# A change to a kernel

A Trainium2 kernel in Tile. Each change is traced through the code before it is run; then its result is given, and at the end why.

## The inputs

From the reference program:

~~~python
D_MODEL = 1024
BATCH = 1
SEQ = 256
DEPTH = 2
HEAD_DIM = 64
MOBA_HEADS = 8
SB_HEADS = 8
MOBA_WIDTH = MOBA_HEADS * HEAD_DIM
SB_WIDTH = SB_HEADS * HEAD_DIM
ATTN_IN = 3 * (MOBA_WIDTH + SB_WIDTH)
ATTN_OUT = MOBA_WIDTH + SB_WIDTH
MOBA_BLOCK = 256
MOBA_TOPK = 3
MOBA_Q_CHUNK = 32
SB_Q_BLOCK = 128
ROPE_THETA = 500000.0
ROPE_DIMS = HEAD_DIM // 4
GDN_HEADS = 8
GDN_HEAD_DIM = 128
GDN_WIDTH = GDN_HEADS * GDN_HEAD_DIM
GDN_IN = 4 * GDN_WIDTH + 2 * GDN_HEADS
GDN_CONV = 4
GDN_CHUNK = 64
FFN_HIDDEN = -(-8 * D_MODEL // (3 * 256)) * 256
N_EVEN = (DEPTH + 1) // 2
N_ODD = DEPTH // 2
EPS = 1e-6
CTX_LEN = 256
GRID_W = 64
D_FF = 2816
N_MOD = 9
D_MIX = 1024
F_GROUPS = 4
F_GROUP_DIM = 64
F_W = F_GROUPS * F_GROUP_DIM
CONV_HEADS = 4
CONV_HEAD_DIM = 64
CONV_W = CONV_HEADS * CONV_HEAD_DIM
CONV_K = 3
MLA_HEADS = 8
QK_NOPE = 64
QK_ROPE = 32
V_DIM = 64
Q_LORA = 384
KV_LORA = 256
MLA_OUT = MLA_HEADS * V_DIM
ROPE_BASE = 10000.0
AXIS_ROPE = QK_ROPE // 2
Q_BLOCK = 128
def setup_inputs(seed=0):
    out = dict(first_inputs(seed))
    for name, value in second_inputs(seed + 1).items():
        if name != "x":
            out[name + "_2"] = value
    return out
def setup_inputs(seed=0):
    import zlib
    import numpy as np
    out = dict(_drawn_inputs(seed))
    spreads = {}
    factors = {'norm_mix_g': 2.749,
     'gdn_norm_g': 4.95,
     'ctx_2': 3.817,
     'ffn1_norm_2': 8.0,
     'mix_norm_2': 5.676,
     'q_norm_2': 38.927,
     'kv_norm_2': 41.057,
     'ffn2_norm_2': 42.153,
     'final_norm_2': 8.129}
    for name, (base, spread) in spreads.items():
        noise = np.random.default_rng([zlib.crc32(name.encode()), seed]).standard_normal(out[name].shape)
        drawn = base * np.exp(spread * noise) if base else spread * noise
        out[name] = jnp.asarray(drawn.astype(out[name].dtype))
    for name, factor in factors.items():
        out[name] = (out[name] * factor).astype(out[name].dtype)
    return out
~~~

## The kernel

This version passes the check below. Parts that the changes do not touch are left out, as marked.

~~~python
import math
from contextlib import ExitStack
import numpy as np
import concourse.bass as bass
import concourse.tile as tile
from concourse import mybir
F32 = mybir.dt.float32
F32R = mybir.dt.float32r
I32 = mybir.dt.int32
AF = mybir.ActivationFunctionType
OP = mybir.AluOpType
AX = mybir.AxisListType
T = 256
D = 1024
KT = D // 128
FT = 2816 // 128
EPS = 1e-6
MODS_IN, MODS_OUT = 10, 10
THIRDS = [(0, 8), (8, 15), (15, 22)]
UNIT = 1024
# ... lines 21 to 24 left out
def _mods(name, l, ch):
    return [("mod", (name, l, ch, kt), [(name, l, kt * 128, ch * 1024, 1024)]) for kt in range(KT)]
def _cols(key, name, l, c0, w=128, kts=KT):
    return ("mat", key, [(name, l, kt * 128, c0, w) for kt in range(kts)])
def _rows(key, name, l, m, k0, k1):
    return ("mat", key, [(name, l, k * 128, m * 128, 128) for k in range(k0, k1)])
def _spread(units, mods, every):
    out, mods = mods[:3], mods[3:]
    for i, u in enumerate(units):
        out.append(u)
# ... lines 35 to 47 stand in the diff
    u = []
    for t, (j0, j1) in enumerate(THIRDS):
        for j in range(j0, j1):
            u.append(_cols((key, "g", j), win, l, j * 128))
            u.append(_cols((key, "u", j), win, l, 2816 + j * 128))
        for m in range(KT):
            u.append(_rows((key, "o", t, m), wout, l, m, j0, j1))
    return u
def _mix_units(l):
    w = "w_in_2"
    u = [_cols(("kv", l, j), w, l, 1408 + j * 128) for j in range(2)]
    u.append(_cols(("kr", l), "w_kr", l, 0))
# ... lines 60 to 69 stand in the diff
    return u
def plan():
    def A(l, *chs):
# ... lines 73 to 79 stand in the diff
        for m in range(4):
            q.append(_cols(("q" + s, m), a, 0, base + m * 128))
# ... lines 82 to 88 stand in the diff
            q.append(("mat", ("ao", s, m), [("attn_w_out", 0, (4 * s + k) * 128, (m + i) * 128, 128)
                                            for i in range(2) for k in range(4)]))
    u += _spread(q, A(0, 4, 5), 1)
    u += _evenly(_ffn_units(("f", 0), "ffn_w_in", "ffn_w_out", 0), A(1, 0, 1), MODS_IN, MODS_OUT)
    g = "gdn_w_in"
    q = [("mat", ("ab",), [("gdn_ab", None, kt * 128, 0, 128) for kt in range(KT)])]
    for h in range(8):
# ... lines 96 to 109 stand in the diff
WIDTH = [sum(b[4] for b in x[2]) for x in PLAN]
OFFS = np.concatenate([[0], np.cumsum([w * 128 for w in WIDTH])]).tolist()
WTOTAL = OFFS[-1]
def pack_weights(inp):
    arr = dict(inp)
    g = inp["gdn_w_in"][0]
    ab = np.zeros((D, 128), np.float32)
# ... lines 117 to 130 left out
    for (kind, key, blocks), w, o in zip(PLAN, WIDTH, OFFS):
        v = out[o:o + 128 * w].reshape(128, w)
        c = 0
        for name, l, r0, c0, cw in blocks:
# ... lines 135 to 140 left out
COLS = {}
# ... lines 142 to 174 left out
def constants():
# ... lines 176 to 190 left out
    st = np.where(p[:, None] < p[None, :], 0.0, NEG)
# ... lines 192 to 221 left out
    for g in range(2):
        s = slice(64 * g, 64 * g + 64)
# ... lines 224 to 227 left out
    row, col = (n // 64).astype(f), (n % 64).astype(f)
    inv = f(1.0) / (f(10000.0) ** (np.arange(0, 16, 2, dtype=f) / f(16.0)))
    ang = np.stack([row[:, None] * inv, col[:, None] * inv], 1).astype(f)
    ang = ang[:, np.array([0, 0, 1, 1]), :].reshape(256, 32).T
# ... lines 232 to 254 stand in the diff
    RAW, RAWM, SPL = 6, 3, 5
    LOOK, LOOKS = 12, 3
    def __init__(self, tc, es, a):
        self.tc, self.nc, self.a = tc, tc.nc, a
        def pool(name, bufs=1, **k):
            return es.enter_context(tc.tile_pool(name=name, bufs=bufs, **k))
        self.cp = pool("const")
        self.xp = pool("x")
        self.rp = pool("raw", self.RAW)
        self.rm = pool("rawm", self.RAWM)
        self.sp = pool("spl", self.SPL)
        self.np_ = pool("norm")
        self.sm = pool("small", 8)
        self.pp = pool("psum", space=bass.MemoryType.PSUM)
        self.pos = self.pd = self.ps = 0
        self.raw, self.spl = {}, {}
        self.mod = {}
# ... lines 272 to 276 left out
    def phase(self, name):
        if self.pes is not None:
            self.pes.close()
        self.pes = ExitStack()
        if name:
            self.tags = PHASES[name]
            self.wp = self.pes.enter_context(self.tc.tile_pool(name=name, bufs=1, reuse_waits="tile"))
# ... lines 284 to 286 left out
    def t(self, tag, n=None, dt=F32):
        pool, (c, b) = (self.ep, self.early[tag]) if tag in self.early else (self.wp, self.tags[tag])
        return pool.tile([128, n or c], dt, name=self.named(tag), tag=tag, bufs=b)
    def col(self, n):
        return self.sm.tile([128, n], F32, name=self.named("s"), tag="s")
# ... lines 292 to 297 left out
    def mm(self):
        return self.psum("mm", 3)
    def ax(self):
        return self.psum("ax", 3)
    def pump(self):
# ... lines 303 to 309 stand in the diff
            self.pd += 1
        ahead, i = 0, self.pos
        while i < self.pd and ahead < self.LOOKS:
            if PLAN[i][0] == "mat":
                ahead += 1
                if i >= self.ps:
                    n = WIDTH[i]
                    r = self.raw.pop(i)
                    h = self.sp.tile([128, UNIT], F32R, name=f"h{i}", tag="wh")
                    lo = self.sp.tile([128, UNIT], F32R, name=f"l{i}", tag="wl")
                    nc.scalar.copy(h[:, :n], r[:, :n])
                    nc.vector.tensor_tensor(lo[:, :n], r[:, :n], h[:, :n].bitcast(F32), op=OP.subtract)
                    self.spl[i] = Unit(h, lo)
                    self.ps = i + 1
            i += 1
    def get(self, key):
        self.flush()
        i = self.pos
        assert PLAN[i][1] == key, (PLAN[i][1], key)
# ... lines 329 to 336 stand in the diff
            self.pos += 1
    def mm3(self, out, u, j, ah, al, start, stop, w=128):
        nc = self.nc
        wh, wl = u.hi[:, j * w:j * w + w], u.lo[:, j * w:j * w + w]
        nc.tensor.matmul(out, wh, ah, start=start, stop=False)
        nc.tensor.matmul(out, wh, al, start=False, stop=False)
        nc.tensor.matmul(out, wl, ah, start=False, stop=stop)
    def mmt(self, out, ah, al, u, j, start, stop, w=512):
        nc = self.nc
        wh, wl = u.hi[:, j * w:j * w + w], u.lo[:, j * w:j * w + w]
        nc.tensor.matmul(out, ah, wh, start=start, stop=False)
        nc.tensor.matmul(out, ah, wl, start=False, stop=False)
        nc.tensor.matmul(out, al, wh, start=False, stop=stop)
    def gemm(self, u, h, c0, c1, p=None):
        p = self.mm()[:, :c1 - c0] if p is None else p
        k = len(h)
        for j, (ah, al) in enumerate(h):
            self.mm3(p, u, j, ah[:, c0:c1], al[:, c0:c1], j == 0, j == k - 1)
        return p
    def lead(self, units, h, c0, c1):
        ps = [(self.ax if i % 2 else self.mm)()[:, :c1 - c0] for i in range(len(units))]
        k = len(h)
        for j, (ah, al) in enumerate(h):
            for u, p in zip(units, ps):
                self.mm3(p, u, j, ah[:, c0:c1], al[:, c0:c1], j == 0, j == k - 1)
        return ps
    def pair(self, tag, n):
        if n <= T:
            t = self.t(tag, 512, F32R)
            return t[:, :n], t[:, T:T + n]
        return self.t(tag, 512, F32R)[:, :n], self.t(tag, 512, F32R)[:, :n]
    def split(self, src, hi, lo):
        self.nc.scalar.copy(hi, src)
        self.nc.vector.tensor_tensor(lo, src, hi.bitcast(F32), op=OP.subtract)
        return hi, lo
# ... lines 372 to 381 left out
    def act(self, out, src, func, **k):
        self.table(LOG_SET if func in (AF.Exp, AF.Ln) else SILU_SET)
        i = self.nc.scalar.activation(out, src, func, **k)
        self.after(i, self.table_load)
        self.table_users.append(i)
    def mod_unit(self, key, r, acc):
        self.settle()
        name, l, ch, kt = key
        s0, ns = (0, 1) if name == "ada_w" else (1, 2)
        if kt == 0:
            if acc:
                self.macc = [self.t("macc") for _ in range(ns)]
            else:
                self.pmod = self.psum("md", 1)
        if not acc:
            self.mod_rows(self.pmod, self.cond[:, kt, :], r, kt == 0, kt == KT - 1)
            if kt == KT - 1:
# ... lines 399 to 414 stand in the diff
                                  start=start, stop=stop)
    def settle(self):
        if self.unsettled is not None:
            key, s0, acc = self.unsettled
            self.unsettled = None
            p = self.psum("md", 1)
            for s, a in enumerate(acc):
                self.mod_rows(p, self.pick[:, s0 + s, :], a, s == 0, s == len(acc) - 1)
            self.mod_end(key, p)
    def mod_end(self, key, p):
        nc = self.nc
        name, l, ch, _ = key
# ... lines 427 to 432 left out
        ns = 1 if name == "ada_w" else 2
        t = self.keep(8 * ns, f"mod_{name}_{l}_{ch}")
        o, _ = COLS["ada_b" if ns == 1 else "b_mod_2"]
# ... lines 436 to 443 left out
        self.mod[name, l, ch] = t
    def gain(self, name, l, gname, ch):
        t = self.mod[name, l, ch]
        o = COLS[gname][0] + 8 * l
        ns = 1 if name == "ada_w" else 2
        r = self.keep(8 * ns, f"gain_{name}_{l}_{ch}")
        for s in range(ns):
            self.nc.vector.scalar_tensor_tensor(r[:, 8 * s:8 * s + 8], t[:, 8 * s:8 * s + 8], 1.0,
                                                self.cols[:, o:o + 8], op0=OP.add, op1=OP.mult)
        return r
    def rsq(self, ss, inv, eps=EPS):
        nc = self.nc
        r, y, a = self.nrm("r", T, 3), self.nrm("y", T, 2), self.nrm("a", T, 2)
        self.act(y, ss, AF.Ln, scale=inv, bias=self.eps[eps])
        self.act(y, y, AF.Exp, scale=-0.5)
        nc.scalar.activation(r, y, AF.Copy, scale=-0.5 * inv)
        nc.vector.tensor_tensor(a, y, y, op=OP.mult)
        nc.vector.scalar_tensor_tensor(a, ss, eps / inv, a, op0=OP.add, op1=OP.mult)
        nc.vector.scalar_tensor_tensor(r, a, -3.0 / inv, r, op0=OP.add, op1=OP.mult)
        return r
    def stats(self, total=KT, gains=None):
        return {"gains": gains, "acc": None, "first": {}, "n": {}, "total": total, "p": {}}
    def push(self, st, src, c0, c1):
# ... lines 467 to 469 left out
        if st["gains"] is not None:
            o = st["gains"] + st["n"].get(0, 0)
            nc.scalar.activation(s[:, T:], src[:, :T], AF.Square, scale=self.cols[:, o:o + 1])
            c0, c1 = 0, 2 * T
# ... lines 474 to 483 left out
            e.tensor_tensor(a, st["first"][c0 // T][:, c] if n == 2 else a, s[:, c], op=OP.add)
        if n == tot:
            for g in range(c0 // T, c1 // T):
                p = st["p"][g] = (self.ax() if g else self.psum("nm", 1))[:, :T]
                cg = slice(g * T, g * T + T)
                if tot > 1:
                    a = st["acc"] if tot > 2 else st["first"][g]
                    nc.tensor.matmul(p, self.ones, a[:, cg], start=True, stop=False)
                nc.tensor.matmul(p, self.ones, s[:, cg], start=tot == 1, stop=True)
    def enter(self, st, ns, A, B, lead):
        if callable(st):
            return st(lead)
        h = [self.pair("h", ns * T) for _ in range(KT)]
        rs = [self.rsq(st["p"][s], 1.0 / D) for s in range(ns)]
        for s in range(ns):
# ... lines 499 to 504 stand in the diff
        for k in range(KT):
            t = self.t("t")
            a, b = A[:, 8 * s + k:8 * s + k + 1], B[:, 8 * s + k:8 * s + k + 1]
            nc.vector.scalar_tensor_tensor(t, self.x[k][:, c], a, r, op0=OP.mult, op1=OP.mult)
            nc.scalar.activation(h[k][0][:, c], t, AF.Identity, bias=b)
            nc.vector.scalar_tensor_tensor(h[k][1][:, c], t, b, h[k][0][:, c].bitcast(F32),
                                           op0=OP.add, op1=OP.subtract)
    def resid(self, m, p, c0, c1, gate):
        for s in range(c0 // T, c1 // T):
            v = self.x[m][:, s * T:s * T + T]
            self.nc.vector.scalar_tensor_tensor(v, p[:, s * T - c0:s * T + T - c0],
                                                gate[:, 8 * s + m:8 * s + m + 1], v, op0=OP.mult, op1=OP.add)
# ... lines 517 to 524 stand in the diff
        if lead < KT:
            us = [self.get(units(m)) for m in range(lead, KT)]
            for s in range(ns):
                for m in range(lead, KT):
                    p = self.gemm(us[m - lead], src, s * T, s * T + T)
                    self.resid(m, p, s * T, s * T + T, gate())
                    self.push(st, self.x[m], s * T, s * T + T)
    def ffn(self, key, st, ns, A, B, gate, more, before_last=None):
# ... lines 533 to 540 stand in the diff
                hid[j] = self.pair("hid", n)
            self.split(s[:, :c1 - c0], hid[j][0][:, c0:c1], hid[j][1][:, c0:c1])
        def lead(h, s):
# ... lines 544 to 560 stand in the diff
                if before_last:
                    before_last()
            self.project_out(lambda m: (key, "o", t, m), [hid[j] for j in range(j0, j1)], ns, gate,
                             new if t == 2 else None, tail=t == 2)
        return new
    def rope_tables(self):
        nc = self.nc
        pi = self.sm.tile([128, T], I32, name="pos_i", tag="me", bufs=1)
        nc.scalar.dma_start(pi, bass.AP(tensor=self.a["pos"].tensor, offset=self.a["pos"].offset,
                                        ap=[[0, 128], [1, T]]))
        ang, kk, rr = self.t("u"), self.t("u"), self.t("u")
        nc.vector.tensor_copy(kk, pi)
        o = COLS["inv_freq"][0]
        nc.vector.tensor_scalar(ang, kk, self.cols[:, o:o + 1], None, op0=OP.mult)
        tab = self.t("tab")
        magic = 12582912.0
        c1, c2 = 6.28125, 0.0019350051879882812
        c3 = 2 * math.pi - c1 - c2
        for i, (sh, add) in enumerate(((0.25, math.pi / 2), (0.0, 0.0))):
            nc.vector.tensor_scalar(kk, ang, 1 / (2 * math.pi), sh, op0=OP.mult, op1=OP.add)
            nc.vector.tensor_scalar(kk, kk, magic, None, op0=OP.add)
            nc.vector.tensor_scalar(kk, kk, magic, None, op0=OP.subtract)
            nc.vector.scalar_tensor_tensor(rr, kk, -c1, ang, op0=OP.mult, op1=OP.add)
            nc.vector.scalar_tensor_tensor(rr, kk, -c2, rr, op0=OP.mult, op1=OP.add)
            nc.vector.scalar_tensor_tensor(rr, kk, -c3, rr, op0=OP.mult, op1=OP.add)
            if add:
                nc.vector.tensor_scalar(rr, rr, add, None, op0=OP.add)
            nc.vector.tensor_scalar(rr, rr, math.pi, -math.pi, op0=OP.min, op1=OP.max)
            self.act(tab[:, i * T:i * T + T], rr, AF.Sin)
        return tab[:, :T], tab[:, T:]
    def vproj(self, key, h):
        ps = [self.mm(), self.mm()]
        for g in range(4):
            u = self.get((key, g))
            for i in range(2):
                kt = 2 * g + i
                ah, al = h[kt]
                for tt in range(2):
                    s = slice(128 * tt, 128 * tt + 128)
                    self.mmt(ps[tt], ah[:, s], al[:, s], u, i, kt == 0, kt == KT - 1)
        out = []
        for tt in range(2):
            v = self.t("v")
            self.nc.scalar.copy(v, ps[tt])
            out.append(v)
# ... lines 606 to 613 stand in the diff
        o = self.ax()
        for a in range(2):
            r = o[64 * a:64 * a + 64, :]
            h = slice((2 * hp + a) * 64, (2 * hp + a) * 64 + 64)
            nc.tensor.matmul(r[:, 0:128], v[0][:, h], pt[:, a, 0:128], start=True, stop=True)
            nc.tensor.matmul(r[:, 128:256], v[0][:, h], pt[:, a, 128:256], start=True, stop=False)
            nc.tensor.matmul(r[:, 128:256], v[1][:, h], pt[:, a, 256:384], start=False, stop=True)
        return self.split(o[:, :T], *self.pair("og", T))
    def moba_proj(self, h):
        nc = self.nc
        cos, sin = self.rope
        qz, ks = [], []
        for m in range(4):
            pq = self.gemm(self.get(("qa", m)), h, 0, T)
            pk = self.gemm(self.get(("ka", m)), h, 0, T)
            for p, i in ((pq, 0), (pk, 1)):
# ... lines 630 to 636 stand in the diff
                    kk = self.x[m][:, T:]
                    nc.vector.tensor_tensor(kk, t, u, op=OP.add)
                    ks.append(kk)
# ... lines 640 to 645 stand in the diff
        mx, tot = self.col(na), self.col(na)
        nc.vector.tensor_reduce(mx, s, axis=AX.X, op=OP.max)
        nc.vector.tensor_scalar(mx, mx, -scale, None, op0=OP.mult)
        for a in range(na):
            self.act(P[:, a], s[:, a], AF.Exp, scale=scale, bias=mx[:, a:a + 1],
                                 accum_out=tot[:, a:a + 1])
        nc.vector.reciprocal(tot, tot)
        for a in range(na):
            nc.vector.tensor_scalar(P[:, a], P[:, a], tot[:, a:a + 1], None, op0=OP.mult)
    def moba_scores(self, qkv, hp):
        nc = self.nc
        qz, ks, v = qkv
        P = self.t("pz").rearrange("p (a k) -> p a k", a=2)
        for qt in range(2):
            n = 128 * (qt + 1)
            s = self.mm().rearrange("p (a k) -> p a k", a=2)[:, :, :n]
            for a in range(2):
                q0 = a * T + qt * 128
                nc.tensor.matmul(s[:, a], qz[hp][:, q0:q0 + 128], ks[hp][:, :n], start=True, stop=True)
            sm = self.t("sm").rearrange("p (a k) -> p a k", a=2)[:, :, :n]
# ... lines 666 to 669 left out
    def moba_values(self, qkv, hp, P):
        nc = self.nc
        pt = self.t("pt").rearrange("p (a k) -> p a k", a=2)
# ... lines 673 to 689 left out
    def sb_scores(self, qkv, hp):
# ... lines 691 to 698 left out
            nc.vector.scalar_tensor_tensor(z[:, a], s[:, :384], 0.125, self.c["m_sb"], op0=OP.mult, op1=OP.add)
        nc.scalar.activation(e, z, AF.Abs)
        self.act(e, e, AF.Exp, scale=-1.0)
        self.act(e, e, AF.Ln, bias=1.0)
        nc.vector.scalar_tensor_tensor(e, z, 0.0, e, op0=OP.max, op1=OP.add)
        return z, e
    def sb_weights(self, z, e):
        nc = self.nc
        tl = self.c["tril"]
        for a in range(2):
            c = self.ax()
            nc.tensor.matmul(c[:, 0:128], tl, e[:, a, 0:128], start=True, stop=True)
            nc.tensor.matmul(c[:, 128:256], tl, e[:, a, 128:256], start=True, stop=False)
            nc.tensor.matmul(c[:, 128:256], self.ones, e[:, a, 256:384], start=False, stop=True)
# ... lines 713 to 720 stand in the diff
            if i < 4:
                P[i] = self.moba_scores(qa, i)
            if i > 0:
                oa.append(self.moba_values(qa, i - 1, P[i - 1]))
# ... lines 725 to 763 left out
        for tt in range(2):
# ... lines 765 to 769 left out
        for tt in range(2):
            nc.tensor.matmul(c[:, 8 * tt:8 * tt + 8], self.c["trimid"], gb[:, 64 * tt:64 * tt + 8],
                             start=True, stop=True)
# ... lines 773 to 778 left out
        nc.scalar.activation(y, p, AF.Copy, scale=w[3])
# ... lines 780 to 807 left out
        at, lt = self.t("at"), self.t("lt")
        p = self.ax()
        nc.tensor.matmul(p[:, 0:128], self.bcol(hd), c["trimid"], start=True, stop=True)
        nc.tensor.matmul(p[:, 128:256], self.bcol(hd), c["upper"], start=True, stop=False)
        nc.tensor.matmul(p[:, 128:256], self.bcol(64 + hd), self.triu, start=False, stop=True)
        nc.tensor.matmul(p[:, 256:384], self.bcol(64 + hd), c["trimid"], start=True, stop=True)
# ... lines 814 to 822 left out
        for tt in range(2):
# ... lines 824 to 833 left out
        for tt in range(2):
            s = slice(128 * tt, 128 * tt + 128)
            nc.tensor.transpose(pv[:, s], v[:, s], self.ident)
        for tt in range(2):
# ... lines 838 to 890 left out
    def gdn_read(self, mats, dt):
        nc = self.nc
        G = range(len(mats) // 2)
        uv, out = {}, []
# ... lines 895 to 934 left out
    def gdn(self, st, A, B, gate):
# ... lines 936 to 987 left out
    def mix(self, l, st, A, B, gate, ns):
        nc, c = self.nc, self.c
        no = T * ns
        raw, us = {}, {}
        first = (("kv", l, 0), ("kv", l, 1), ("kr", l), ("ql", l, 0))
        def put(key, p, c0, c1):
            if key not in raw:
                raw[key] = self.t("raw")
            nc.scalar.copy(raw[key][:, c0:c1], p)
        def lead(h, s):
# ... lines 998 to 1007 stand in the diff
                cc = slice(s * T, s * T + T)
                st = self.stats(len(tiles))
                for t in tiles:
                    self.push(st, t, s * T, s * T + T)
                r = self.rsq(st["p"][s], 1.0 / (128 * len(tiles)))
                for j, t in enumerate(tiles):
                    nc.vector.scalar_tensor_tensor(t[:, cc], t[:, cc], self.cols[:, o + j:o + j + 1], r,
                                                   op0=OP.mult, op1=OP.mult)
        h = self.enter(st, 2, A, B, lead)
        for j in (1, 2):
            put(("ql", l, j), self.gemm(self.get(("ql", l, j)), h, 0, no), 0, no)
        kv = [raw["kv", l, j] for j in range(2)]
        ql = [raw["ql", l, j] for j in range(3)]
        kr = raw["kr", l]
        normed(kv, "kv_norm_2", 512)
# ... lines 1023 to 1041 stand in the diff
            ps = [self.mm() for _ in range(2)]
            for j in range(2):
                for kt in range(2):
                    self.mm3(ps[j], u, 2 * (i + j) + kt, kv[kt][0], kv[kt][1], kt == 0, kt == 1)
            for j in range(2):
# ... lines 1047 to 1055 stand in the diff
        src = [self.split(t[:, :no], *self.pair("h", no)) for t in o]
        new = self.stats()
        self.project_out(lambda m: ("mo", l, m), src, ns, gate, new)
        return new
    def fourier(self, l, h, ns):
        nc, c = self.nc, self.c
        no = T * ns
        us, out = [], []
        for j in range(2):
            p = self.gemm(self.get(("f", l, j)), h, 0, no)
# ... lines 1066 to 1069 left out
        for s in range(ns):
            P = []
            for nt in range(2):
                ps = self.ax()
# ... lines 1074 to 1079 left out
            for j in range(2):
                ps = self.ax()
# ... lines 1082 to 1088 left out
    def conv(self, l, h, ns):
        nc = self.nc
        no = T * ns
# ... lines 1092 to 1110 left out
        for j in range(2):
            p = self.gemm(self.get(("cb", l, j)), h, 0, no)
            nc.vector.tensor_tensor(out[j][:, :no], out[j][:, :no], p, op=OP.mult)
        return out
    def rope2(self, t, rows):
        nc = self.nc
        ps = self.ax()
        nc.tensor.matmul(ps[:, :T], self.c["rot2"], t[:, :T], start=True, stop=True)
        u = self.t("ru")
        tab = self.c["rope2"]
        nc.vector.tensor_tensor(u[rows], ps[rows, :T], tab[rows, T:], op=OP.mult)
        nc.vector.tensor_tensor(t[rows, :T], t[rows, :T], tab[rows, :T], op=OP.mult)
# ... lines 1123 to 1136 stand in the diff
        P = self.t("tmp")[:, :k.shape[-1]]
        self.softmax_rows(s[:, None, :], 1, ATTN_SCALE, P[:, None, :])
        return P
    def values(self, P, V, o):
        nc = self.nc
        nb = len(V)
        p = self.ax()[:, :128 * nb]
        for b in range(nb):
            nc.tensor.transpose(p[:, 128 * b:128 * b + 128], P[:, 128 * b:128 * b + 128], self.ident)
        pt = self.t("pt")[:, :128 * nb]
        nc.scalar.copy(pt, p)
        for b in range(nb):
            nc.tensor.matmul(o, V[b], pt[:, 128 * b:128 * b + 128], start=b == 0, stop=b == nb - 1)
    def attend(self, Q, queries, K, V, ns, out):
        Q = {0: Q}
        blocks = [(p, s, a, qt) for p in range(4) for s in range(ns) for a in range(2) for qt in range(2)]
        per, P, o = 4 * ns, {}, None
        for i in range(len(blocks) + AHEAD):
# ... lines 1155 to 1164 stand in the diff
                    o = self.ax()
                h = slice(128 * p + 64 * a, 128 * p + 64 * a + 64)
                self.values(P.pop(i - AHEAD), [v[:, h] for v in V[2 * s:]],
                            o[64 * a:64 * a + 64, 128 * qt:128 * qt + 128])
                if a == qt == 1:
                    self.nc.scalar.copy(out[p][:, s * T:s * T + T], o[:, :T])
    def load_consts(self, i, tag):
# ... lines 1172 to 1178 stand in the diff
            o += CONST[x].shape[1]
        return c
    def scaled(self, r, gname):
        o = COLS[gname][0]
        for k in range(KT):
            v = self.x[k][:, :T]
            self.nc.vector.scalar_tensor_tensor(v, v, self.cols[:, o + k:o + k + 1], r, op0=OP.mult, op1=OP.mult)
            yield k, v
# ... lines 1187 to 1201 stand in the diff
            nc.vector.memset(self.eps[e], e)
        cond = self.cp.tile([128, KT, 32], F32, name="cond")
        self.cond = cond
        nc.gpsimd.memset(cond, 0.0)
        self.pick = self.cp.tile([128, 3, 32], F32, name="pick")
        nc.gpsimd.memset(self.pick, 0.0)
        for i, n in enumerate(("c", "c_2", "c_ctx_2")):
# ... lines 1209 to 1216 stand in the diff
            self.push(st, self.x[k], 0, T)
        def mods(name, l, i, gname):
            self.flush()
            self.settle()
# ... lines 1221 to 1226 stand in the diff
                self.push(new, self.x[k], T, 512)
            self.early = {"h": (512, 16)}
            h = first["h"] = [self.pair("h", 512) for _ in range(KT)]
            self.early = {}
            first["mods"] = self.gain("w_mod_2", 0, "ffn1_norm_2", 1), self.mod["w_mod_2", 0, 0]
            self.enter_stream(self.rsq(new["p"][1], 1.0 / D), 1, *first["mods"], h)
# ... lines 1233 to 1240 stand in the diff
            if l:
                self.ep = es2.enter_context(self.tc.tile_pool(name="early", bufs=1, side="right", reuse_waits="tile"))
            A, B, gate = mods("ada_w", l, 3, "norm_ffn_g")
            st = self.ffn(("f", l), st, 1, A, B, gate, COLS["final_norm_g"][0] if l else None,
                          before_last=context if l else None)
            self.dump(f"x{2 * l + 1}")
        def change(lead):
            s1, s2 = st["p"][0], st["p"][1]
            v = self.t("t")
            nc.scalar.copy(v, s1)
# ... lines 1251 to 1254 left out
            A, B = first["mods"]
# ... lines 1256 to 1266 left out
        for l in range(2):
            last = l == 1
            if l:
                self.phase("ffn2")
                A, B, gate = mods(w, l, 0, "ffn1_norm_2")
# ... lines 1272 to 1280 left out
            A, B, gate = mods(w, l, 3, "mix_norm_2")
# ... lines 1282 to 1284 left out
            A, B, gate = mods(w, l, 6, "ffn2_norm_2")
# ... lines 1286 to 1320 left out
~~~

## The check

Each version is built for the chip and then run in the instruction-level simulator with its race detector on. The run must end, and the outputs must be finite and agree with the reference within bounds. A version can fail by a data race, a semaphore race, a deadlock, NaN or inf, wrong values, a read of memory that it has not written, or a refusal by the build. The simulator fills memory that was never written with NaN and refuses most reads of bytes that still belong to an earlier tile. Tile gives a tile its slot at its first write; tiles of one tag take their slots in the order in which the code first writes them, while other ready work may be reordered; a deadlock over slots is found when the kernel is built. The race detector takes semaphore waits and drains, with what follows from them, as order. Queue order serves between TensorE's matmuls and transposes, except in the row-tile case below; on another engine it does not order a compute instruction's write after an earlier compute instruction's read, whatever the distance. It also counts as data races, when nothing orders them, two engines on one PSUM bank and 32-partition quadrant, reads included; two matmuls from different row tiles of one tiling mode into one bank and quadrant; and two Pool instructions in which different Q7 cores both read or both write the same 16 partitions, the cores being counted from each operand's start partition. A wait on an engine's compute instruction covers its earlier compute instructions. Most reads of SBUF or PSUM bytes last written under another tensor's name are refused, padding included.

## Change 1, to the kernel above

~~~diff
--- before.py
+++ after.py
@@ -35,13 +35,13 @@
         if i % every == every - 1 and mods:
             out.append(mods.pop(0))
     return out + mods
-def _evenly(units, mods, a, b):
+def _evenly(units, mods, a, b, kind="acc"):
     n = len(units) - a - b
     out, k = [], 0
     for i, u in enumerate(units):
         out.append(u)
         while k < len(mods) and i >= a + k * n // len(mods):
-            out.append(("acc",) + mods[k][1:])
+            out.append((kind,) + mods[k][1:])
             k += 1
     return out
 def _ffn_units(key, win, wout, l):
@@ -60,10 +60,10 @@
     u += [_cols(("ql", l, j), w, l, 1024 + j * 128) for j in range(3)]
     for n, o in (("f", 0), ("cc", 512), ("cx", 768), ("cb", 256)):
         u += [_cols((n, l, j), w, l, o + j * 128) for j in range(2)]
-    u.append(("mat", ("uv", l), [("w_ukv_v", l, kt * 128, 0, 512) for kt in range(2)]))
+    u.append(("mat", ("uk", l), [("w_ukn", l, kt * 128, n * 128, 128) for n in range(4) for kt in range(2)]))
     for p in range(4):
         if p == 1:
-            u.append(("mat", ("uk", l), [("w_ukn", l, kt * 128, n * 128, 128) for n in range(4) for kt in range(2)]))
+            u.append(("mat", ("uv", l), [("w_ukv_v", l, kt * 128, 0, 512) for kt in range(2)]))
         u.append(("mat", ("uq", l, p), [("w_uqp", l, kt * 128, (2 * p + i) * 128, 128)
                                         for i in range(2) for kt in range(3)]))
     u += [_rows(("mo", l, m), "w_out_2", l, m, 0, 8) for m in range(8)]
@@ -73,7 +73,7 @@
         return sum([_mods("ada_w", l, c) for c in chs], [])
     def B(l, *chs):
         return sum([_mods("w_mod_2", l, c) for c in chs], [])
-    u = A(0, 0, 1)
+    u = A(0, 1, 0)
     a = "attn_w_in"
     q = []
     for s, base in (("a", 0), ("b", 1536)):
@@ -82,7 +82,7 @@
             q.append(_cols(("k" + s, m), a, 0, base + 512 + m * 128))
         for h in range(4):
             q.append(("mat", ("v" + s, h), [(a, 0, (2 * h + i) * 128, base + 1024, 512) for i in range(2)]))
-    u += _spread(q, A(0, 2, 3), 2)
+    u += _evenly(q, A(0, 2, 3), 4, 0)
     q = []
     for s in range(2):
         for m in range(0, 8, 2):
@@ -96,14 +96,14 @@
         q += [_cols((s, h), g, 0, i * 1024 + h * 128) for i, s in enumerate("qkv")]
     q += [_cols(("z", h), g, 0, 3072 + h * 128) for h in range(8)]
     q += [_rows(("go", s, m), "gdn_w_out", 0, m, 4 * s, 4 * s + 4) for s in range(2) for m in range(8)]
-    u += _spread(q, A(1, 2, 3, 4), 1)
+    u += _evenly(q, A(1, 2, 3, 4), 0, 4, "mod")
     u += A(1, 5)
-    u += _evenly(_ffn_units(("f", 1), "ffn_w_in", "ffn_w_out", 1), B(0, 1, 0, 2), MODS_IN, MODS_OUT)
-    u += _evenly(_ffn_units(("f1", 0), "ffn1_w_in_2", "ffn1_w_out_2", 0), B(0, 3, 4, 5, 6, 7), MODS_IN, MODS_OUT)
-    u += _spread(_mix_units(0), B(0, 8), 2)
+    u += _evenly(_ffn_units(("f", 1), "ffn_w_in", "ffn_w_out", 1), B(0, 1, 0), MODS_IN, 2 * MODS_OUT)
+    u += _evenly(_ffn_units(("f1", 0), "ffn1_w_in_2", "ffn1_w_out_2", 0), B(0, 2, 3, 4, 5, 6, 7, 8), 5, MODS_OUT)
+    u += _mix_units(0)
     u += _evenly(_ffn_units(("f2", 0), "ffn2_w_in_2", "ffn2_w_out_2", 0), B(1, 0, 1, 2, 3), MODS_IN, MODS_OUT)
-    u += _evenly(_ffn_units(("f1", 1), "ffn1_w_in_2", "ffn1_w_out_2", 1), B(1, 4, 5, 6, 7), MODS_IN, MODS_OUT)
-    u += _spread(_mix_units(1), B(1, 8), 2)
+    u += _evenly(_ffn_units(("f1", 1), "ffn1_w_in_2", "ffn1_w_out_2", 1), B(1, 4, 5, 6, 7, 8), MODS_IN, MODS_OUT)
+    u += _mix_units(1)
     u += _ffn_units(("f2", 1), "ffn2_w_in_2", "ffn2_w_out_2", 1)
     return u
 PLAN = plan()
@@ -232,23 +232,24 @@
     c["rope2"] = np.concatenate([np.tile(np.cos(ang), (4, 1)), np.tile(np.sin(ang), (4, 1))], 1)
     return {k: np.ascontiguousarray(v.astype(np.float32)) for k, v in c.items()}
 CONST = constants()
-CONST_GROUPS = (("ident", "ones", "triu"),
-                ("tril", "trimid", "upper", "half", "m_causal", "m_sb", "rot1", "m_lev"),
+CONST_GROUPS = (("ident", "ones", "triu", "half", "rot1"),
+                ("tril", "trimid", "upper", "m_causal", "m_sb", "m_lev"),
                 ("rot2", "dft_n", "dft_d", "rope2"))
 class Unit:
     def __init__(self, hi, lo):
         self.hi, self.lo = hi, lo
 PHASES = {
     "attn": {"h": (512, 8), "qz": (512, 6), "v": (512, 4), "u": (256, 4), "og": (512, 8), "pz": (768, 3),
-             "sm": (512, 2), "e": (768, 1), "pt": (768, 1), "tab": (512, 1), "t": (256, 2)},
-    "ffn1": {"h": (512, 8), "t": (256, 4), "s": (256, 3), "hid": (512, 11), "macc": (1024, 2)},
-    "ffn2": {"h": (512, 16), "t": (256, 4), "s": (512, 2), "hid": (512, 18), "macc": (1024, 2)},
+             "macc": (1024, 1), "sm": (512, 2), "e": (768, 1), "pt": (768, 1), "tab": (512, 1), "t": (256, 2)},
+    "ffn1": {"hb": (KT * 520, 1), "t": (256, 3), "s": (256, 4), "hid": (512, 11), "macc": (1024, 2), "mprod": (1024, 1)},
+    "ffn2": {"h": (512, 16), "t": (256, 4), "s": (512, 2), "hid": (512, 18), "macc": (1024, 2), "mprod": (1024, 1)},
     "gdn": {"h": (512, 8), "t": (256, 2), "qk": (512, 5), "v": (256, 5), "at": (384, 4), "lt": (384, 4),
             "vb": (256, 4), "dec": (384, 2), "kb": (256, 1), "m": (512, 2), "dt": (512, 3), "d": (512, 2),
             "y": (512, 2), "uu": (512, 2), "os": (512, 4), "ga": (256, 3)},
     "mix": {"h": (512, 18), "t": (256, 2), "raw": (512, 6), "tmp": (512, 4), "o": (512, 8), "pt": (512, 4), "ru": (256, 1)},
 }
 LEAD = 2
+FIRST = 2 * KT
 AHEAD = 2
 TAIL = 3
 class Builder:
@@ -303,7 +304,7 @@
         nc = self.nc
         while self.pd < min(len(PLAN), self.pos + self.LOOK):
             kind, n, i = PLAN[self.pd][0], WIDTH[self.pd], self.pd
-            p, tag = (self.rp, "raw") if kind == "mat" else (self.rm, "rawm")
+            p, tag = (self.rp, "raw") if kind == "mat" or i < FIRST and i % 3 else (self.rm, "rawm")
             t = p.tile([128, UNIT], F32, name=f"r{i}", tag=tag)
             nc.sync.dma_start(t[:, :n], self.a["w"][OFFS[i]:OFFS[i] + 128 * n].rearrange("(p c) -> p c", p=128))
             self.raw[i] = t
@@ -329,8 +330,9 @@
         self.pump()
         self.pos += 1
         return self.spl.pop(i)
-    def flush(self):
-        while self.pos < len(PLAN) and PLAN[self.pos][0] != "mat":
+    def flush(self, n=len(PLAN)):
+        end = self.pos + n
+        while self.pos < min(end, len(PLAN)) and PLAN[self.pos][0] != "mat":
             self.pump()
             r = self.raw.pop(self.pos)
             self.mod_unit(PLAN[self.pos][1], r, PLAN[self.pos][0] == "acc")
@@ -399,16 +401,18 @@
                 self.mod_end(key, self.pmod)
             return
         for s, a in enumerate(self.macc):
-            e = self.mod_engine(s, kt)
             w = self.cond[:, kt, s0 + s:s0 + s + 1]
             if kt == 0:
-                e.tensor_scalar(a, r, w, None, op0=OP.mult)
+                self.nc.scalar.activation(a, r, AF.Copy, scale=w)
+                continue
+            if ns == 1 and "mprod" in self.tags:
+                t = self.t("mprod")
+                self.nc.scalar.activation(t, r, AF.Copy, scale=w)
+                self.nc.gpsimd.tensor_tensor(a, a, t, op=OP.add)
             else:
-                e.scalar_tensor_tensor(a, r, w, a, op0=OP.mult, op1=OP.add)
+                self.nc.vector.scalar_tensor_tensor(a, r, w, a, op0=OP.mult, op1=OP.add)
         if kt == KT - 1:
             self.unsettled = key, s0, self.macc
-    def mod_engine(self, s, kt):
-        return self.nc.vector
     def mod_rows(self, p, w, r, start, stop):
         for g in range(4):
             self.nc.tensor.matmul(p[32 * g:32 * g + 32, :256], w, r[:, 256 * g:256 * g + 256],
@@ -499,6 +503,16 @@
             self.enter_stream(rs[s], s, A, B, h)
             lead(h, s)
         return h
+    def enter_raw(self, st, A, B):
+        nc = self.nc
+        t = self.t("hb", dt=F32R).rearrange("p (k e c) -> p k e c", k=KT, e=2)
+        for i in range(2):
+            self.split(B[:, :KT], t[:, :, 0, T + i], t[:, :, 1, T + i])
+        for k in range(KT):
+            hi, lo, a, x = t[:, k, 0, :T], t[:, k, 1, :T], A[:, k:k + 1], self.x[k][:, :T]
+            nc.scalar.activation(hi, x, AF.Copy, scale=a)
+            nc.vector.scalar_tensor_tensor(lo, x, a, hi.bitcast(F32), op0=OP.mult, op1=OP.subtract)
+        return self.rsq(st["p"][0], 1.0 / D), [(t[:, k, 0, :T + 2], t[:, k, 1, :T + 2]) for k in range(KT)]
     def enter_stream(self, r, s, A, B, h):
         nc = self.nc
         c = slice(s * T, s * T + T)
@@ -517,8 +531,9 @@
     def project_out(self, units, src, ns, gate, st, tail=True):
         n = ns * T
         lead = KT - TAIL if ns > 1 and tail else KT
+        ps = self.lead([self.get(units(m)) for m in range(3)], src, 0, n) if ns == 1 else []
         for m in range(lead):
-            p = self.gemm(self.get(units(m)), src, 0, n)
+            p = ps[m] if m < len(ps) else self.gemm(self.get(units(m)), src, 0, n)
             self.resid(m, p, 0, n, gate())
             if st is not None:
                 self.push(st, self.x[m], 0, n)
@@ -533,8 +548,18 @@
         nc = self.nc
         n = ns * T
         hid, us = {}, {}
+        def act_raw(j, pg, pu):
+            g, s, b = self.t("s"), self.t("s"), self.col(2)
+            for i, (p, v) in enumerate(((pg, g), (pu, s))):
+                nc.scalar.copy(b[:, i:i + 1], p[:, T:T + 1])
+                nc.vector.tensor_tensor(v, p[:, :T], r, op=OP.mult)
+            self.act(g, g, AF.Silu, bias=b[:, 0:1])
+            nc.vector.scalar_tensor_tensor(s, s, b[:, 1:2], g, op0=OP.add, op1=OP.mult)
+            hid[j] = self.split(s, *self.pair("hid", T))
         def act(j, pg, pu, c0, c1):
-            s = self.t("s", n if ns > 1 else T)
+            if ns == 1:
+                return act_raw(j, pg, pu)
+            s = self.t("s")
             self.act(s[:, :c1 - c0], pg, AF.Silu)
             nc.vector.tensor_tensor(s[:, :c1 - c0], s[:, :c1 - c0], pu, op=OP.mult)
             if j not in hid:
@@ -544,17 +569,22 @@
             if not us:
                 for j in range(LEAD):
                     us[j] = (self.get((key, "g", j)), self.get((key, "u", j)))
-            ps = self.lead([u for j in range(LEAD) for u in us[j]], h, s * T, s * T + T)
+            ps = self.lead([u for j in range(LEAD) for u in us[j]], h, s * T, s * T + w)
             for j in range(LEAD):
                 pg, pu = ps[2 * j:2 * j + 2]
                 c = (s * T, s * T + T)
                 act(j, pg, pu, *c)
-        h = self.enter(st, ns, A, B, lead)
+        w = T + 2 if ns == 1 else T
+        if ns == 1:
+            r, h = self.enter_raw(st, A, B)
+            lead(h, 0)
+        else:
+            h = self.enter(st, ns, A, B, lead)
         new = self.stats(gains=more) if more is not False else None
         for t, (j0, j1) in enumerate(THIRDS):
             for j in range(max(j0, LEAD), j1):
-                pg = self.gemm(self.get((key, "g", j)), h, 0, n)
-                pu = self.gemm(self.get((key, "u", j)), h, 0, n)
+                pg = self.gemm(self.get((key, "g", j)), h, 0, ns * w)
+                pu = self.gemm(self.get((key, "u", j)), h, 0, ns * w)
                 act(j, pg, pu, 0, n)
             if t == 2:
                 self.table(LOG_SET)
@@ -606,8 +636,8 @@
         return out
     def headsplit(self, src):
         z = self.t("qz")
-        self.nc.scalar.activation(z[:, :T], src, AF.Copy, scale=self.c["half"][:, 0:1])
-        self.nc.vector.tensor_scalar(z[:, T:], src, self.c["half"][:, 1:2], None, op0=OP.mult)
+        self.nc.scalar.activation(z[:, :T], src, AF.Copy, scale=self.c0["half"][:, 0:1])
+        self.nc.vector.tensor_scalar(z[:, T:], src, self.c0["half"][:, 1:2], None, op0=OP.mult)
         return z
     def av(self, pt, v, hp):
         nc = self.nc
@@ -630,7 +660,7 @@
                 t, u = self.t("u"), self.t("u")
                 nc.scalar.copy(t, p)
                 pr = self.ax()
-                nc.tensor.matmul(pr[:, :T], self.c["rot1"], t, start=True, stop=True)
+                nc.tensor.matmul(pr[:, :T], self.c0["rot1"], t, start=True, stop=True)
                 nc.vector.tensor_tensor(u, pr[:, :T], sin, op=OP.mult)
                 nc.gpsimd.tensor_tensor(t, t, cos, op=OP.mult)
                 if i:
@@ -640,6 +670,7 @@
                 else:
                     nc.vector.tensor_tensor(t, t, u, op=OP.add)
                     qz.append(self.headsplit(t))
+        self.c = self.load_consts(1, "cst1")
         return qz, ks, self.vproj("va", h)
     def softmax_rows(self, s, na, scale, P):
         nc = self.nc
@@ -713,8 +744,19 @@
             nc.tensor.matmul(c[:, 256:384], tl, e[:, a, 256:384], start=True, stop=True)
             nc.vector.tensor_tensor(z[:, a], z[:, a], c[:, :384], op=OP.subtract)
         self.act(z, z, AF.Exp)
-    def attention(self, st, A, B, gate):
-        h = self.enter(st, 1, A, B, lambda h, s: None)
+    def scale(self, st, A):
+        r = self.rsq(st["p"][0], 1.0 / D)
+        for k, x in enumerate(self.x):
+            self.nc.vector.scalar_tensor_tensor(x[:, T:], x[:, :T], A[:, k:k + 1], r, op0=OP.mult, op1=OP.mult)
+    def shift(self, B):
+        h = [self.pair("h", T) for _ in range(KT)]
+        for k, (hi, lo) in enumerate(h):
+            t, b = self.x[k][:, T:], B[:, k:k + 1]
+            self.nc.scalar.activation(hi, t, AF.Identity, bias=b)
+            self.nc.vector.scalar_tensor_tensor(lo, t, b, hi.bitcast(F32), op0=OP.add, op1=OP.subtract)
+        return h
+    def attention(self, B, gate):
+        h = self.shift(B)
         qa = self.moba_proj(h)
         P, oa, ob, ze = {}, [], [], {}
         for i in range(5):
@@ -998,10 +1040,10 @@
             if s == 0:
                 for key in first:
                     us[key] = self.get(key)
-            for key in first:
-                if key[0] != "ql" or s < ns:
-                    cc = (s * T, s * T + T)
-                    put(key, self.gemm(us[key], h, *cc), *cc)
+            keys = [key for key in first if key[0] != "ql" or s < ns]
+            cc = (s * T, s * T + T)
+            for key, p in zip(keys, self.lead([us[key] for key in keys], h, *cc)):
+                put(key, p, *cc)
         def normed(tiles, gname, cols):
             o = COLS[gname][0] + len(tiles) * l
             for s in range(cols // T):
@@ -1023,19 +1065,9 @@
         normed(ql, "q_norm_2", no)
         self.rope2(kr, slice(0, 128))
         o = self.fourier(l, h, ns) + self.conv(l, h, ns)
-        kv = [self.split(t, *self.pair("h", 512)) for t in kv]
-        u = self.get(("uv", l))
-        V = []
-        for tt in range(4):
-            ps = self.mm()
-            s = slice(128 * tt, 128 * tt + 128)
-            for kt in range(2):
-                self.mmt(ps, kv[kt][0][:, s], kv[kt][1][:, s], u, kt, kt == 0, kt == 1)
-            V.append(self.t("h"))
-            nc.vector.tensor_copy(V[tt], ps)
+        kv = [self.split(t, self.t("pt", dt=F32R), self.t("pt", dt=F32R)) for t in kv]
         ql = [self.split(t[:, :no], *self.pair("h", no)) for t in ql]
         queries = [self.queries(l, p, ql, no) for p in range(4)]
-        Q = list(queries[0])
         u = self.get(("uk", l))
         K = []
         for i in (0, 2):
@@ -1047,9 +1079,19 @@
                 a, b = self.t("h"), self.t("h")
                 nc.scalar.copy(a[0:64], ps[j][0:64])
                 nc.vector.tensor_copy(b[64:128], ps[j][64:128])
-                nc.vector.tensor_copy(a[64:128], kr[64:128])
-                nc.vector.tensor_copy(b[0:64], kr[0:64])
+                nc.gpsimd.tensor_copy(a[64:128], kr[64:128])
+                nc.gpsimd.tensor_copy(b[0:64], kr[0:64])
                 K += [a, b]
+        Q = list(queries[0])
+        u = self.get(("uv", l))
+        V = []
+        for tt in range(4):
+            ps = self.mm()
+            s = slice(128 * tt, 128 * tt + 128)
+            for kt in range(2):
+                self.mmt(ps, kv[kt][0][:, s], kv[kt][1][:, s], u, kt, kt == 0, kt == 1)
+            V.append(self.t("h"))
+            nc.vector.tensor_copy(V[tt], ps)
         out = [self.t("o") for _ in range(4)]
         o += out
         self.attend(Q, queries, K, V, ns, out)
@@ -1123,14 +1165,18 @@
         nc.vector.tensor_tensor(t[rows, :T], t[rows, :T], u[rows], op=OP.add)
     def queries(self, l, p, ql, no):
         u = self.get(("uq", l, p))
-        for i in range(2):
-            ps = self.mm()
-            for kt in range(3):
-                self.mm3(ps[:, :no], u, 3 * i + kt, ql[kt][0], ql[kt][1], kt == 0, kt == 2)
-            q = self.t("raw")
-            self.nc.scalar.copy(q[:, :no], ps[:, :no])
-            self.rope2(q, slice(64, 96) if i == 0 else slice(0, 32))
-            yield q
+        last = None
+        for i in range(3):
+            if last is not None:
+                self.rope2(last, slice(64, 96) if i == 1 else slice(0, 32))
+            if i < 2:
+                ps = self.mm()
+                for kt in range(3):
+                    self.mm3(ps[:, :no], u, 3 * i + kt, ql[kt][0], ql[kt][1], kt == 0, kt == 2)
+                q = self.t("raw")
+                self.nc.scalar.copy(q[:, :no], ps[:, :no])
+            yield last
+            last = q
     def weights(self, q, k):
         s = self.mm()[:, :k.shape[-1]]
         self.nc.tensor.matmul(s, q, k, start=True, stop=True)
@@ -1155,10 +1201,10 @@
             if i < len(blocks):
                 p, s, a, qt = blocks[i]
                 j = i % per - per // 2
-                if p < 3 and j in (0, 1):
+                if p < 3 and -3 < j < 1:
                     Q.setdefault(p + 1, []).append(next(queries[p + 1]))
                 q0, k0 = s * T + 128 * qt, s * T
-                P[i] = self.weights(Q[p][a][:, q0:q0 + 128], K[2 * p + a][:, k0:])
+                P[i] = self.weights(Q[p][1 + a][:, q0:q0 + 128], K[2 * p + a][:, k0:])
             if i >= AHEAD:
                 p, s, a, qt = blocks[i - AHEAD]
                 if a == qt == 0:
@@ -1172,7 +1218,7 @@
         names = CONST_GROUPS[i]
         n = sum(CONST[x].shape[1] for x in names)
         t = self.cp.tile([128, n], F32, name=f"const{i}", tag=tag)
-        self.nc.scalar.dma_start(t, self.a[f"const{i}"])
+        self.nc.sync.dma_start(t, self.a[f"const{i}"])
         o, c = 0, {}
         for x in names:
             c[x] = t[:, o:o + CONST[x].shape[1]]
@@ -1187,15 +1233,18 @@
     def build(self):
         nc, a = self.nc, self.a
         self.cols = self.keep(NCOL, "cols")
-        nc.scalar.dma_start(self.cols, a["cols"])
+        nc.sync.dma_start(self.cols, a["cols"])
+        self.phase("attn")
+        self.rope = self.rope_tables()
+        g0 = self.load_consts(0, "cst0")
+        self.c0 = g0
+        self.ident, self.ones, self.triu = g0["ident"], g0["ones"], g0["triu"]
+        self.pump()
         self.x = []
         for k in range(KT):
             t = self.xp.tile([128, 512], F32, name=f"x{k}")
             nc.scalar.dma_start(t[:, :T], a["xT"][:, k])
             self.x.append(t)
-        g0 = self.load_consts(0, "cst0")
-        self.ident, self.ones, self.triu = g0["ident"], g0["ones"], g0["triu"]
-        self.c = self.load_consts(1, "cst1")
         self.eps = {}
         for e in (EPS, EPS * EPS):
             self.eps[e] = self.keep(1, f"eps{e}")
@@ -1209,8 +1258,6 @@
             nc.gpsimd.memset(self.pick[:, i, i:i + 1], 1.0)
             o = COLS[n][0]
             self.act(cond[:, :, i], self.cols[:, o:o + 8], AF.Silu)
-        self.phase("attn")
-        self.rope = self.rope_tables()
         self.table(LOG_SET)
         st = self.stats()
         for k in range(KT):
@@ -1221,6 +1268,7 @@
             return self.gain(name, l, gname, i + 1), self.mod[name, l, i], lambda: self.mod[name, l, i + 2]
         first = {}
         def context():
+            self.settle()
             new = self.stats()
             for k in range(KT):
                 nc.scalar.dma_start(self.x[k][:, T:], a["ctxT"][:, k])
@@ -1233,8 +1281,12 @@
         for l in range(2):
             if l:
                 self.phase("gdn")
-            A, B, gate = mods("ada_w", l, 0, "norm_mix_g")
-            st = (self.gdn if l else self.attention)(st, A, B, gate)
+                st = self.gdn(st, *mods("ada_w", l, 0, "norm_mix_g"))
+            else:
+                self.flush(KT)
+                self.scale(st, self.gain("ada_w", 0, "norm_mix_g", 1))
+                self.flush()
+                st = self.attention(self.mod["ada_w", 0, 0], lambda: self.mod["ada_w", 0, 2])
             self.dump(f"x{2 * l}")
             self.phase("ffn1")
             es2 = ExitStack()
~~~

### Trace

1. The diff, in order:
- `_evenly` gains `kind`. In the mix plan `uk` and `uv` trade places. `A(0, 1, 0)` comes first, and mods are redistributed.
- `half` and `rot1` move to constant group 0.
- `PHASES`: `macc` in attn; `hb` replaces `h` in ffn1; `mprod` is new.
- The first 16 mods use both raw pools. `flush(n)` is bounded. `mod_unit` works on ScalarE, Pool and VectorE.
- `enter_raw` and `act_raw` are new, and `project_out` leads with three units.
- `moba_proj` loads constants 1 at its end; attention enters through `scale`/`shift`.
- Mix: `lead`, kv in `pt`, kr copies on Pool, a three-yield `queries`.
- Constants and columns go on the sync queue; build order changes; `context` settles.

2. Attn mods. `q` has 24 units, and `_evenly(q, A(0, 2, 3), 4, 0)` gives n=20 for 16 mods. Mod k follows unit 4+k*20//16: k=0 after 4, k=8 after 14, k=15 after 22. Is the single `macc` overwritten before it is read? `mod_unit` runs `self.settle()` before taking a new one, so channel 2's reads precede channel 3's tile. Channel 3 finishes at the get of unit 23, and the next plan entry is channel 4's first mod, whose `settle()` runs inside attn. No macc survives that phase.

3. Channel timing elsewhere. `flush(KT)` consumes entries 0..7, exactly channel 1, so `gain("ada_w", 0, ..., 1)` finds its key; the second flush gives channel 0. In `("f", 1)`, B(0,1,0) has n=68-10-20=38, so its last mod follows unit 10+35=45. `before_last` runs after unit 59, and the added `self.settle()` finishes channel 0 before `self.mod["w_mod_2", 0, 0]`. In `("f1", 0)`, n=53 over 56 mods: channel 2 ends after unit 11, channel 3 opens after unit 12 and settles it; the first gate is read at unit 16. Channel 8's last follows unit 57. Gates for mix (5) and ffn2 (8) come later still.

4. Startup queue. Does the 12-entry lookahead block? rawm takes 0,3,6,9 and raw takes 1,2,4,5,7,8,10,11. DMA 9 waits for entry 0's matmuls, and 10 and 11 for entries 1 and 2. Those readers need `cond`, hence `cols`, whose DMA now stands before `pump()` on sync. Nothing loops. `rope_tables` needs `cols`, `pos` and the attn pool, all placed ahead of it.

5. Constants 1 behind weights on sync. After unit 7's get the queue reaches unit 13 and about mod 7. Mod 7's rawm slot waits for mod 4, read when unit 10 is fetched in `vproj`. `vproj` uses no constant from group 1; `rot1` and `half` are read through `self.c0`. So the DMA in front of constants 1 is freed by work that does not need them.

6. `mod_unit`. The first trip is ScalarE Copy with a per-partition scale into `macc`; later ns=1 trips in ffn1 write `mprod` on ScalarE and add on Pool; ns=2 trips run on VectorE. All operands are SBUF, fp32, 1024 columns, so Pool is legal. `mprod` has one slot, rewritten after Pool's read by Tile's release. In attn the `"mprod" in self.tags` test is false, so no missing tag there.

7. `enter_raw`. `hb` is 4160 columns = 8*2*260, and 258 are used. Columns T and T+1 come from `split(B...)`, 0..255 from the loop, so every matmul column is written. The product is W(xA) with WB in column 256; `act_raw` forms p*r+b, equal to W(xAr+B). The PSUM width of 258 fits a 512-column bank. `r` has three slots; `context`'s `rsq` takes another after the last `act_raw`. Two `s` tiles per act fit four. The column copy and multiply on one bank by ScalarE and VectorE are serialized by Tile. The phase chosen for `("f2", 1)` is in lines left out; nothing printed shows it lacking `hb`.

8. `project_out` with ns=1. Three units are held; the second and third gets split one more each, making five of five spl slots. PSUM takes mm, ax, mm from three each. The results then go to `resid` in order m=0,1,2, so plan order holds.

9. Mix order. The plan reads uk, uq0, uv, uq1; the code gets uk, `list(queries[0])`, uv, then `queries[1]`. The generator yields None, q0, q1, with q0 rotated on rows 64..95 and q1 on 0..31. `Q[p][1 + a]` matches. For ns=2 the nexts fall at i%8 = 2,3,4; for ns=1 at i%4 = 0,1,2: three each, before the next p begins.

10. Slots in mix. After enter's 16, `h` serves ql 6 + K 8 + V 4 = 18 of 18 live for ns=2. kv fills `pt` 4 of 4, released by the V matmuls before `values` writes `pt`. No cycle appears.

11. Pool copies of kr. `a[64:128]` puts core 0 on partitions 64..79, while a full-height Pool instruction has core 4 there. Could the two meet unordered? The a and b copies are on disjoint halves. Later full-height pushes depend on attention, which reads K. Earlier, the ql push may use Pool, its engine being in lines left out. K takes slots that h held, so its writes wait for conv's last matmuls on TensorE, and a wait covers that engine's earlier instructions. In code order the ones-matmul of ql's statistics comes before fourier and conv; if TensorE's queue keeps that order, that push would be covered. Conv's own engines are left out, so this stays a small residual risk. The Trainium skill (GPSIMD Engine Reference) warns that consecutive Pool instructions are no barrier between cores; only the waits serve here.

12. Space. `mprod` is first written only where ns=1 in ffn1; the `acc` mods of the ffn1 phase beside the early pool are ns=2, so it never takes it. Peak there grows by about 256 bytes of `hb`. ffn2's `mprod` is never written. The full total cannot be formed.

13. Every followed chain closes. The riskiest new access is `nc.gpsimd.tensor_copy(a[64:128], kr[64:128])`, held by the wait on the slot's conv matmuls; a Pool-core race through hidden lines is the main remaining way to fail, with space or a hidden phase name behind it. A pass is the forecast.

Verdict before the run: it passes the check (chance of passing: 73 in 100).

### Result

The version passed the check.

## Why change 1 passed

A near version deadlocked:

~~~text
DeadlockException: Deadlock detected!
Tile r499_15666 (needed by I-15667, InstDMACopy from kernel.py::313) is waiting for a slot of tag 'rawm' of pool 'rawm' (bufs=3); all of that tag's slots are held by r492_15285, r494_15297, r497_15597.
Tile h474_14515 (needed by I-14517, InstTensorCopy from kernel.py::325) is waiting for a slot of tag 'wh' of pool 'spl' (bufs=5); all of that tag's slots are held by h469_13910, h470_13968, h471_14010, h472_14119, h473_14317.
[cut]
~~~

From that version to this one (the hunks that bear on the fault; 6 others are left out):

~~~diff
--- before.py
+++ after.py
@@ -1071,5 +1066,5 @@
         self.rope2(kr, slice(0, 128))
         o = self.fourier(l, h, ns) + self.conv(l, h, ns)
-        kv = [self.split(t, *self.pair("h", 512)) for t in kv]
+        kv = [self.split(t, self.t("pt", dt=F32R), self.t("pt", dt=F32R)) for t in kv]
         ql = [self.split(t[:, :no], *self.pair("h", no)) for t in ql]
         queries = [self.queries(l, p, ql, no) for p in range(4)]
~~~

The easiest place to break is the `h` tag in mix, with 18 slots. With `ns` = 2, ql takes 6, K 8 and V 4: exactly 18. ql lives until the last `queries`, and K and V until `attend`. The two kv splits need four more tiles, still read by the V matmuls.

The line that keeps this right is `kv = [self.split(t, self.t("pt", dt=F32R), self.t("pt", dt=F32R)) for t in kv]`. It puts kv in the four `pt` slots, free again before `values` writes there.

The near version had `*self.pair("h", 512)`. There kv 4, ql 6 and K 8 filled all 18 slots before V. V[0] could get a slot only from kv, which the `tt` = 3 matmuls still read. Those need a fourth `mm` bank of three, and the first three wait to be copied into V.

Counting the plan, entry 469 is `("uv", 0)`. The message shows h469 still held, followed by uq1, uq2, uq3 and the first `mo`, with h474 waiting. Slot r499 is likely a consequence further down the queue. The part of the message shown does not print the `h` wait itself; it follows from the slot count above.

Before change 1, V came before K: kv 4, V 4, ql 6 and four of K made 18, and the last kv matmuls needed only PSUM.

The rule is Tile's: a tile's release depends on all its accessors, so it keeps its slot until its last reader. The message shows which tiles hold the slots and which wait for them, not the last readers.

The trace in hindsight. Step 10 decided it: "18 of 18 live for ns=2" with kv in `pt`, "4 of 4", recounts correctly and is exactly what the near version lacked. It closed briefly, without saying that kv back in `h` would block V[0]. The plan counts of steps 2, 3, 5 and 9 also recount.

Steps 7, 11 and 12 rested partly on left-out lines: the phase used by `("f2", 1)`, the Pool engine of the statistics with conv's engines, and the space total. The pass settles these for the simulator and the build: `hb` was available, no Pool race was reported and the space sufficed. It does not settle the Pool order on the chip.

To carry over. When a change reorders producers that share one slot tag, count the tiles still live at each first write, and check whether a slot's release needs a PSUM bank that is itself waiting to be evacuated into that tag.
